# Mixer projections reordered, interleaved two pairs at a time and moved under the manual schedule, with rope, convolution and first-head work deferred to a side queue

A Trainium2 kernel in Tile, reviewed for correctness before it was run.

## The reference

~~~python
import math
import jax, jax.numpy as jnp
from jax import lax
import numpy as np
D_MODEL = 1024
BATCH = 1
SEQ = 1024
DEPTH = 1
CHUNK = 64
Q_BLOCK = 128
CONV_WIDTH = D_MODEL // 2
CONV_K = 3
DA_HEADS = 4
DA_HEAD_DIM = 64
DA_V_DIM = 2 * DA_HEAD_DIM
DA_QK_WIDTH = 2 * DA_HEADS * DA_HEAD_DIM
DA_V_WIDTH = DA_HEADS * DA_V_DIM
D_FF = 2816
ROPE_THETA = 10000.0
NORM_EPS = 1e-6
LAMBDA_STD = 0.1
IN_SPLITS = [CONV_WIDTH, CONV_WIDTH, CONV_WIDTH, DA_QK_WIDTH, DA_QK_WIDTH, DA_V_WIDTH, D_MODEL, D_MODEL]
IN_WIDTH = sum(IN_SPLITS)
kernel_name = "hybrid_conv_diffattn_macaron_block"
def rms_norm(x, g):
    xf = x.astype(jnp.float32)
    y = xf * lax.rsqrt(jnp.mean(xf * xf, axis=-1, keepdims=True) + NORM_EPS)
    return (y * g.astype(jnp.float32)).astype(x.dtype)
def swiglu(x, w_gate, w_up, w_down):
    return (jax.nn.silu(x @ w_gate) * (x @ w_up)) @ w_down
def rope_tables(seq, dim):
    inv_freq = 1.0 / (ROPE_THETA ** (jnp.arange(0, dim, 2, dtype=jnp.float32) / dim))
    ang = jnp.arange(seq, dtype=jnp.float32)[:, None] * inv_freq[None, :]
    return jnp.cos(ang)[:, None, :], jnp.sin(ang)[:, None, :]
def apply_rope(x, cos, sin):
    xf = x.astype(jnp.float32)
    x1, x2 = jnp.split(xf, 2, axis=-1)
    out = jnp.concatenate([x1 * cos - x2 * sin, x2 * cos + x1 * sin], axis=-1)
    return out.astype(x.dtype)
def short_gated_conv(xc, b_gate, c_gate, conv_w):
    z = c_gate * xc
    rhs = conv_w[:, None, :].astype(z.dtype)
    zc = lax.conv_general_dilated(z, rhs, window_strides=(1,), padding=[(CONV_K - 1, 0)],
                                  dimension_numbers=('NWC', 'WIO', 'NWC'),
                                  feature_group_count=z.shape[-1])
    return b_gate * zc
def diff_attention(q, k, v, lam):
    bsz, seq = q.shape[0], q.shape[1]
    nb = seq // Q_BLOCK
    scale = 1.0 / math.sqrt(DA_HEAD_DIM)
    k_chunk = jnp.arange(seq) // CHUNK
    qb = q.reshape(bsz, nb, Q_BLOCK, 2 * DA_HEADS, DA_HEAD_DIM).transpose(1, 0, 2, 3, 4)
    def block(args):
        q_blk, blk_idx = args
        s = jnp.einsum('bqhd,bkhd->bhqk', q_blk, k).astype(jnp.float32) * scale
        q_chunk = (blk_idx * Q_BLOCK + jnp.arange(Q_BLOCK)) // CHUNK
        mask = k_chunk[None, :] <= q_chunk[:, None]
        s = jnp.where(mask[None, None], s, -jnp.inf)
        p = jax.nn.softmax(s, axis=-1).reshape(bsz, DA_HEADS, 2, Q_BLOCK, seq)
        a = p[:, :, 0] - lam * p[:, :, 1]
        return jnp.einsum('bhqk,bkhe->bqhe', a.astype(v.dtype), v)
    o = lax.map(block, (qb, jnp.arange(nb)))
    return o.transpose(1, 0, 2, 3, 4).reshape(bsz, seq, DA_HEADS, DA_V_DIM)
def setup_inputs(seed: int = 0) -> dict:
    key = jax.random.key(seed)
    ks = jax.random.split(key, 24)
    f32 = jnp.float32
    def w(k, shape, fan_in):
        return jax.random.normal(k, shape, f32) * (fan_in ** -0.5)
    def gain(k, shape):
        return 1.0 + 0.02 * jax.random.normal(k, shape, f32)
    L = DEPTH
    return {
        "x": jax.random.normal(ks[0], (BATCH, SEQ, D_MODEL), f32),
        "norm_ffn1": gain(ks[1], (L, D_MODEL)),
        "ffn1_gate": w(ks[2], (L, D_MODEL, D_FF), D_MODEL),
        "ffn1_up": w(ks[3], (L, D_MODEL, D_FF), D_MODEL),
        "ffn1_down": w(ks[4], (L, D_FF, D_MODEL), D_FF),
        "norm_mix": gain(ks[5], (L, D_MODEL)),
        "w_in": w(ks[6], (L, D_MODEL, IN_WIDTH), D_MODEL),
        "b_gate": 0.01 * jax.random.normal(ks[7], (L, 2 * D_MODEL), f32),
        "conv_w": w(ks[8], (L, CONV_K, CONV_WIDTH), CONV_K),
        "w_conv_out": w(ks[9], (L, CONV_WIDTH, D_MODEL), CONV_WIDTH),
        "lambda_q1": LAMBDA_STD * jax.random.normal(ks[10], (L, DA_HEAD_DIM), f32),
        "lambda_k1": LAMBDA_STD * jax.random.normal(ks[11], (L, DA_HEAD_DIM), f32),
        "lambda_q2": LAMBDA_STD * jax.random.normal(ks[12], (L, DA_HEAD_DIM), f32),
        "lambda_k2": LAMBDA_STD * jax.random.normal(ks[13], (L, DA_HEAD_DIM), f32),
        "subln_g": gain(ks[14], (L, DA_V_DIM)),
        "w_attn_out": w(ks[15], (L, DA_V_WIDTH, D_MODEL), DA_V_WIDTH),
        "w_o": w(ks[16], (L, D_MODEL, D_MODEL), D_MODEL),
        "norm_ffn2": gain(ks[17], (L, D_MODEL)),
        "ffn2_gate": w(ks[18], (L, D_MODEL, D_FF), D_MODEL),
        "ffn2_up": w(ks[19], (L, D_MODEL, D_FF), D_MODEL),
        "ffn2_down": w(ks[20], (L, D_FF, D_MODEL), D_FF),
        "norm_final": gain(ks[21], (D_MODEL,)),
    }
def reference(x, norm_ffn1, ffn1_gate, ffn1_up, ffn1_down, norm_mix, w_in, b_gate, conv_w,
              w_conv_out, lambda_q1, lambda_k1, lambda_q2, lambda_k2, subln_g, w_attn_out, w_o,
              norm_ffn2, ffn2_gate, ffn2_up, ffn2_down, norm_final):
    bsz, seq, _ = x.shape
    cos, sin = rope_tables(seq, DA_HEAD_DIM)
    split_pts = list(np.cumsum(IN_SPLITS)[:-1])
    h = x
    for l in range(DEPTH):
        h = h + 0.5 * swiglu(rms_norm(h, norm_ffn1[l]), ffn1_gate[l], ffn1_up[l], ffn1_down[l])
        u = rms_norm(h, norm_mix[l])
        proj = u @ w_in[l]
        xc, bg, cg, q, k, v, g_conv, g_attn = jnp.split(proj, split_pts, axis=-1)
        y_conv = short_gated_conv(xc, bg, cg, conv_w[l]) @ w_conv_out[l]
        q = apply_rope(q.reshape(bsz, seq, 2 * DA_HEADS, DA_HEAD_DIM), cos, sin)
        k = apply_rope(k.reshape(bsz, seq, 2 * DA_HEADS, DA_HEAD_DIM), cos, sin)
        v = v.reshape(bsz, seq, DA_HEADS, DA_V_DIM)
        lambda_init = 0.8 - 0.6 * math.exp(-0.3 * l)
        lam = (jnp.exp(jnp.sum(lambda_q1[l].astype(jnp.float32) * lambda_k1[l].astype(jnp.float32)))
               - jnp.exp(jnp.sum(lambda_q2[l].astype(jnp.float32) * lambda_k2[l].astype(jnp.float32)))
               + lambda_init)
        o = diff_attention(q, k, v, lam)
        o = rms_norm(o, subln_g[l]) * (1.0 - lambda_init)
        y_attn = o.reshape(bsz, seq, DA_V_WIDTH) @ w_attn_out[l]
        g_conv = jax.nn.sigmoid(g_conv + b_gate[l, :D_MODEL])
        g_attn = jax.nn.sigmoid(g_attn + b_gate[l, D_MODEL:])
        h = h + (g_conv * y_conv + g_attn * y_attn) @ w_o[l]
        h = h + 0.5 * swiglu(rms_norm(h, norm_ffn2[l]), ffn2_gate[l], ffn2_up[l], ffn2_down[l])
    return rms_norm(h, norm_final)
_drawn_inputs = setup_inputs
def setup_inputs(seed=0):
    import zlib
    import numpy as np
    out = dict(_drawn_inputs(seed))
    spreads = {}
    factors = {'norm_ffn1': 4.77,
     'b_gate': 26.346,
     'lambda_q1': 200.0,
     'subln_g': 41.768,
     'norm_ffn2': 21.657,
     'norm_final': 20.915,
     'lambda_q2': 43.28,
     'lambda_k2': 8.0}
    for name, (base, spread) in spreads.items():
        noise = np.random.default_rng([zlib.crc32(name.encode()), seed]).standard_normal(out[name].shape)
        drawn = base * np.exp(spread * noise) if base else spread * noise
        out[name] = __import__('jax').numpy.asarray(drawn.astype(out[name].dtype))
    for name, factor in factors.items():
        out[name] = (out[name] * factor).astype(out[name].dtype)
    return out
~~~

## The kernel before

This version passed the check below.

Parts that the change does not touch are left out, as marked.

~~~python
import math
from collections import deque
from contextlib import ExitStack
import numpy as np
import concourse.bass as bass
import concourse.tile as tile
from concourse import mybir
from concourse._compat import with_exitstack
from concourse.masks import make_identity
F32 = mybir.dt.float32
F32R = mybir.dt.float32r
AF = mybir.ActivationFunctionType
ALU = mybir.AluOpType
AX = mybir.AxisListType
P = 128
SEQ = 1024
TH = 512
D = 1024
DFF = 2816
NFP = DFF // 256
NWP = 20
EPS = 1e-6
HEADS = 4
LAM_INIT = 0.8 - 0.6 * math.exp(-0.3 * 0)
NEG_BIG = -1.5e38
C_G1, C_GM, C_G2, C_GF = 0, 8, 16, 24
C_BG = 32
C_CW = 48
C_SUB = 60
C_N = 61
ORDER = (2, 1, 7, 6, 4, 5, 3)
A_STEPS = {7: (((0, 0), (0, 0), (1, 0), -1),), 6: (((0, 0), (1, 1), (0, 0), -1),), 5: (((1, 0), (1, 0), (1, 1), 1),)}
A_POST = {6: (((0, 1), (0, 1), (0, 0), -1),)}
A_USE = {1: (0, 0), 2: (0, 1), 3: (0, 1), 4: (1, 1), 5: (1, 0), 6: (0, 0), 7: (0, 0)}
B_STEPS = {7: (((0, 1), (1, 1), (0, 1), -1),), 6: (((0, 0), (0, 1), (0, 0), 1),),
           4: (((1, 0), (1, 0), (0, 0), -1),), 5: (((0, 0), (1, 1), (0, 0), -1),)}
B_USE = {1: (0, 0), 2: (1, 0), 3: (1, 1), 4: (1, 0), 5: (0, 0), 6: (0, 0), 7: (0, 1), 9: (0, 1)}
CHAIN = {2: "z", 1: "x", 7: "w", 6: "x", 4: "w", 5: "x", 3: "x"}
HEADS_OF = (2, 1, 7)
TAKES = {2: (0, 0), 1: (0, 0), 7: (1, 1), 6: (1, 0), 4: (1, 0), 5: (1, 1), 3: (0, 1)}
LAST = {(0, 0): 1, (1, 0): 4, (1, 1): 5, (0, 1): 3}
A_FIRST = {2: (0, 1), 1: (0, 0), 7: (1, 0), 6: (1, 1)}
C_FIRST = {2: (0, 0), 7: (1, 1), 6: (1, 0), 3: (0, 1)}
PLAIN = {(0, 0): 1, (1, 0): 2, (0, 1): 9, (1, 1): 3}
class Operands:
# ... lines 46 to 49 left out
    def plan(self, i):
        if i in self.left or i in self.made:
            return
        self.left[i] = deque()
        def first():
            self.left[i].extend(self.tiles(i))
        self.left[i].append(None)
        def step():
            l = self.left[i]
            if not l:
                return
            if l[0] is None:
                l.popleft()
                first()
            l.popleft()()
        for _ in range(self.pieces(i)):
            self.k.bg.append(step)
    def get(self, i):
        if i not in self.left and i not in self.made:
            self.plan(i)
        l = self.left[i]
        if l and l[0] is None:
            l.popleft()
            l.extend(self.tiles(i))
        while l:
            l.popleft()()
        return self.made[i]
class Blocks(Operands):
# ... lines 78 to 83 left out
    def tiles(self, i):
        k = self.k
        hi, lo = self.made[i] = (k.t("Q", [P, self.nk, TH], F32R), k.t("Q", [P, self.nk, TH], F32R))
        def one(c):
            for dst, a, b, sign in B_STEPS.get(i, ()):
                d, a, b = (self.q[x][t][:, c, :] for x, t in (dst, a, b))
                k.tt(d, a, b, ALU.add if sign > 0 else ALU.subtract)
            x, t = B_USE[i]
            k.split(self.q[x][t][:, c, :], hi[:, c], lo[:, c], key="b")
        return [lambda c=c: one(c) for c in range(self.nk)]
class Stream(Operands):
    def __init__(self, k, src, chunks):
# ... lines 96 to 103 left out
    def spans(self, x):
        j0, j1 = self.chunks[x[1]]
        return [slice(a, min(a + 2, j1 - j0)) for a in range(0, j1 - j0, 2)]
    def pieces(self, x):
        return len(self.spans(x))
    def tiles(self, x):
        k = self.k
        lo = self.raw.pop(x)
        hi = k.t("Q", list(lo.shape), F32R)
        self.made[x] = hi, lo
        return [lambda s=s: k.split(lo[:, s].bitcast(F32), hi[:, s], lo[:, s], key="b") for s in self.spans(x)]
class K:
    BUFS = {"Q": 19, "A": 4, "F": 4, "C": 10}
    AHEAD = 4
    BG = 4
    HP = 400
    def __init__(self, ctx, tc, io):
        self.tc = tc
        self.nc = tc.nc
        self.io = io
        self.n = 0
        ep = lambda **kw: ctx.enter_context(tc.tile_pool(**kw))
        self.sb = ep(name="sb", bufs=1)
        self.psum = ep(name="psum", bufs=1, space=bass.MemoryType.PSUM)
        self.dram = ep(name="dram", bufs=1, space=bass.MemoryType.DRAM)
        self.acc = {}
        self.queue = deque()
        self.bg = deque()
        self.rot = self.na = 0
        self.halves = deque()
        self.fixed = False
    def t(self, tag, shape, dtype=F32, bufs=None):
        self.n += 1
        return self.sb.tile(shape, dtype, tag=tag, name=f"{tag}_{self.n}", bufs=bufs or self.BUFS.get(tag, 1))
    def C(self, dtype=F32):
        return self.t("C", [P, TH], dtype)
    PS_BUFS = {"ps": 1, "sc": 2, "ot": 1, "at": 2}
    def ps(self, tag="ps"):
        self.n += 1
        w = SEQ if tag == "sc" else TH
        return self.psum.tile([P, w], F32, tag=tag, name=f"{tag}_{self.n}", bufs=self.PS_BUFS[tag])
    def psd(self):
        kind = ("sc", "at", "sc", "ps", "half", "ot", "half", "at")[self.rot % 8]
        self.rot += 1
        if kind == "half":
            return self.halves.popleft()
        r = self.ps(kind)
        if kind == "sc":
            self.halves.append(r[:, TH:])
            return r[:, :TH]
        return r
    def dt(self, name, shape):
        return self.dram.tile(shape, F32, tag=name, name=name)
    def submit(self, prep, run):
        self.queue.append((run, prep()))
        if len(self.queue) > self.AHEAD:
            self.step()
    def step(self):
        run, a = self.queue.popleft()
        run(a)
    def flush(self):
        while self.queue:
            self.step()
        self.rot, self.halves = 0, deque()
    def background(self, n=None):
        for _ in range(min(len(self.bg), n or self.BG)):
            self.bg.popleft()()
    def share(self, key, frac):
        a = self.acc.get(key, 0.0) + frac
        hit = a >= 1.0 - 1e-9
        self.acc[key] = a - 1.0 if hit else a
        return hit
    def tt(self, out, a, b, op, pool=0.0, key="tt"):
        e = self.nc.gpsimd if self.share(key, pool) else self.nc.vector
        e.tensor_tensor(out, a, b, op)
    def split(self, src, hi, lo, hi_act=1.0, lo_pool=0.0, key="s"):
        if self.share(key + "h", hi_act):
            self.nc.scalar.copy(hi, src)
        else:
            self.nc.vector.tensor_copy(hi, src)
        self.tt(lo, src, hi.bitcast(F32), ALU.subtract, lo_pool, key + "l")
    def a_sums(self, steps, get):
        for dst, a, b, sign in steps:
            self.tt(get(*dst), get(*a), get(*b), ALU.add if sign > 0 else ALU.subtract)
    def make_a(self, i, get, nk):
        self.na += 1
        o = self.t("AF"[self.na % 2], [P, 2, nk, P], F32R)
        self.split(get(*A_USE[i]), o[:, 0], o[:, 1], key="a")
        return o
    def mm3(self, ps, a, b, nk, first=True):
        hi, lo = b
        mm = lambda *x, **kw: self.nc.tensor.matmul(*x, skip_group_check=True, **kw)
        for k in range(nk):
            mm(ps, a[:, 0, k], hi[:, k], start=first and k == 0, stop=False)
            mm(ps, a[:, 0, k], lo[:, k], start=False, stop=False)
            mm(ps, a[:, 1, k], hi[:, k], start=False, stop=k == nk - 1)
# ... lines 200 to 203 left out
    def pair_jobs(self, raw, B, done, single=None):
        nc = self.nc
        C, bank = {}, {}
        def job(n, i):
            def prep():
                get = lambda o, k: raw[:, o, 4 * k : 4 * k + 4, :]
                self.a_sums(A_STEPS.get(i, ()), get)
                a = self.make_a(i, get, 4)
                self.a_sums(A_POST.get(i, ()), get)
                return a
            def run(a):
                b = B.get(i)
                if i in HEADS_OF:
                    bank[CHAIN[i]] = self.psd()
                ps = bank[CHAIN[i]]
                self.mm3(ps, a, b, 4, i in HEADS_OF)
                if n + 1 < len(ORDER):
                    B.plan(ORDER[n + 1])
                self.background()
                o, t = TAKES[i]
                if (o, t) not in C and LAST[o, t] == i and single is not None:
                    single(o, t, ps)
                    return
                if (o, t) not in C:
                    C[o, t] = self.C()
                    nc.scalar.copy(C[o, t], ps)
                else:
                    nc.vector.tensor_tensor(C[o, t], C[o, t], ps, ALU.add)
                if LAST[o, t] == i:
                    done(o, t, C[o, t])
            return prep, run
        return [job(n, i) for n, i in enumerate(ORDER)]
    def plain_jobs(self, raws, B, dones):
        made, acc = {}, {}
        def job(x, o, t, n, kk):
            def prep():
                if t == 0:
                    self.na += 1
                    a = made[x, o, kk] = self.t("AF"[self.na % 2], [P, 2, 4, P], F32R)
                    self.split(raws[x][:, o, 4 * kk : 4 * kk + 4, :], a[:, 0], a[:, 1], key="pa")
                return made[x, o, kk]
            def run(a):
                hi, lo = B.get(PLAIN[kk, t])
                if n == 0:
                    acc[x, o, t] = self.psd()
                ps = acc[x, o, t]
                mm = self.nc.tensor.matmul
                for q in range(4):
                    mm(ps, a[:, 0, q], hi[:, q], start=n == q == 0, stop=False)
                    mm(ps, a[:, 0, q], lo[:, q], start=False, stop=False)
                    mm(ps, a[:, 1, q], hi[:, q], start=False, stop=n == 1 and q == 3)
                self.background()
                if n == 1:
# ... lines 257 to 259 left out
            return prep, run
        return [job(x, o, t, n, kk) for t in range(2) for n, kk in enumerate((t, 1 - t)) for x in range(len(raws)) for o in range(2)]
    def two(self, a, b):
        return [x for ab in zip(a, b) for x in ab]
    def res(self, nks, W, B, key, h, scale, done, ahead=None, pre=None):
        nc = self.nc
        bank = {}
        steps = [(i, c) for i in ORDER for c in range(len(nks))]
        end = len(nks) - 1
        def job(m, i, c, j):
            nk = nks[c]
            get = lambda o, k: W(o, k, c)[:, :nk, j * P : (j + 1) * P]
            both = lambda o, k: W(o, k, c)[:, :nk, j * P : (j + 2) * P]
            def prep():
                if m == 0 and j == 0:
                    B.get(key(i, c))
                if j == 0 and m + 1 < len(steps):
                    B.plan(key(*steps[m + 1]))
                if j % 2 == 0:
                    self.a_sums(A_STEPS.get(i, ()), both)
                a = self.make_a(i, get, nk)
                if j % 2:
                    self.a_sums(A_POST.get(i, ()), lambda o, k: W(o, k, c)[:, :nk, (j - 1) * P : (j + 1) * P])
                return a
            def run(a):
                b = B.get(key(i, c))
                if m == j == 0:
                    self.fixed = True
                if c == 0 and i in HEADS_OF:
                    if CHAIN[i] == "x":
                        if j % 2 == 0:
# ... lines 291 to 294 left out
                ps = bank[CHAIN[i], j]
                self.mm3(ps, a, b, nk, c == 0 and i in HEADS_OF)
                self.background(2 if i in (2, 1, 7, 6) else None)
                if c < end:
                    return
                o, t = TAKES[i]
                hs = h[o][t][:, j, :]
                nc.vector.scalar_tensor_tensor(hs, ps, scale, hs, ALU.mult, ALU.add)
                if i == 4:
                    done(0, 0, j)
                if LAST[o, t] == i != 1:
                    done(o, t, j)
                if m == len(steps) - 1 and j == 3:
                    self.fixed, self.rot, self.halves = False, 0, deque()
            return prep, run
        for m, (i, c) in enumerate(steps):
            if ahead is not None:
                for x in range(2) if m == 0 else (1,):
                    if m + x < len(steps):
                        ahead(*steps[m + x])
            if (i, c) == (5, end) and pre is not None:
                pre()
            for j in range(4):
                self.submit(*job(m, i, c, j))
    def add_square(self, st, t, sq):
# ... lines 320 to 323 left out
        if st[t][1] == 1:
            self.nc.vector.scalar_tensor_tensor(a, a, D * EPS / P, sq, ALU.add, ALU.add)
        else:
            self.tt(a, a, sq, ALU.add)
# ... lines 328 to 358 left out
    def ffn_in(self, raws, B, wg, wu, gd, j0=0):
        nc = self.nc
        for j in range(j0, NFP):
            rg, ru = raws
            G = {}
# ... lines 364 to 396 left out
    CH = ((0, 3), (3, 7), (7, 11))
    def ffn_out(self, hsrc, gd, wd, done, pre=None):
        nc = self.nc
        h = done.h = [[None, None], [None, None]]
        B = Stream(self, gd, self.CH)
        W = {}
# ... lines 403 to 459 left out
class Start:
# ... lines 461 to 484 left out
    WARM = 20
# ... lines 486 to 515 left out
    def mm(self, x, o, t, kk):
# ... lines 517 to 523 left out
        for q in range(4):
            for n, (y, z) in enumerate(((0, hi), (0, lo), (1, hi))):
                k.nc.tensor.matmul(ps, a[:, y, q], z[:, q], start=kk == q == n == 0, stop=kk == 1 and q == 3 and n == 2)
    def ev(self, x, o, t):
        k, nc = self.k, self.k.nc
# ... lines 529 to 533 left out
        else:
            g = self.G[o, t]
            k.tt(g, g, c, ALU.mult)
            k.finished(self.G, o, t, self.gd, 0)
    def run(self, load):
        k = self.k
        XO = [(0, 0), (0, 1), (1, 0), (1, 1)]
        B = self.B.get
# ... lines 542 to 564 left out
        self.squares(1, 1)
        raws = load()
        self.mm(1, 0, 0, 1)
        self.ev(0, 0, 0)
# ... lines 569 to 588 left out
        self.B.plan(7)
        return raws
class FinishMix(Finish):
    def __init__(self, k, gcol, spill):
# ... lines 593 to 595 left out
        super().apply(t, a, b)
        if (a, t) in self.ud:
            self.k.nc.sync.dma_start(self.ud[a, t][:, b, :], self.B.q[a][t][:, b, :])
class FinishOut(Finish):
    def apply(self, t, a, b):
        super().apply(t, a, b)
        self.k.nc.sync.dma_start(self.k.io["out"][a, t, :, b, :], self.B.q[a][t][:, b, :])
    def after(self, t):
        pass
class Mixer:
    def __init__(self, k):
        self.k = k
        d = k.dt
        self.qk = {(w, p): d(f"qk{w}{p}", [4, 64, SEQ]) for w in "qk" for p in range(2)}
        self.vd = [d(f"vd{h}", [P, SEQ]) for h in range(HEADS)]
        self.yd = [[d(f"yd{a}{t}", [P, 2, TH]) for t in range(2)] for a in range(2)]
        self.od = [[d(f"od{a}{t}", [P, 2, TH]) for t in range(2)] for a in range(2)]
        self.gd = [[d(f"gd{w}{j}", [P, 4, TH]) for j in range(4)] for w in range(2)]
        self.zd = [d(f"zd{j}", [P, SEQ]) for j in range(4)]
    def constants(self):
        k, nc = self.k, self.k.nc
        self.ident = k.t("ident", [P, P])
        make_identity(nc, self.ident)
        mm = k.C()
        nc.gpsimd.memset(mm[:, 0:192], 0.0)
        nc.gpsimd.memset(mm[0:1, 0:64], 1.0)
        nc.gpsimd.memset(mm[0:1, 128:192], NEG_BIG)
        self.mask = k.t("msk", [P, 192], F32R)
        nc.vector.tensor_copy(self.mask, mm[:, 0:192])
        lam = k.C()
        lv = k.C()[:, 0:256]
        nc.sync.dma_start(lv, k.io["lambdas"])
        nc.vector.tensor_tensor(lam[:, 0:64], lv[:, 0:64], lv[:, 64:128], ALU.mult)
        nc.vector.tensor_tensor(lam[:, 64:128], lv[:, 128:192], lv[:, 192:256], ALU.mult)
        ls = k.t("lams", [P, 4])
        nc.vector.tensor_reduce(ls[:, 0:2], lam[:, 0:128].rearrange("p (a b) -> p a b", b=64), AX.X, ALU.add)
        nc.scalar.activation(ls[:, 2:4], ls[:, 0:2], AF.Exp)
        self.nlam = k.t("nlam", [P, 1])
        nc.vector.tensor_tensor(self.nlam, ls[:, 3:4], ls[:, 2:3], ALU.subtract)
        nc.vector.tensor_scalar(self.nlam, self.nlam, LAM_INIT, None, ALU.subtract)
        self.gsub = k.t("gsub", [P, 1])
        nc.vector.tensor_scalar(self.gsub, k.cst[:, C_SUB : C_SUB + 1], -(1.0 - LAM_INIT), None, ALU.mult)
    def rope_done(self, which, p):
        k, nc = self.k, self.k.nc
        X = {}
        def done(o, t, c):
            X[o, t] = c
            if (1 - o, t) not in X:
                return
            x1, x2 = X[0, t], X[1, t]
            cos, sin = self.cs[:, 0, t * TH : (t + 1) * TH], self.cs[:, 1, t * TH : (t + 1) * TH]
            b, d = k.C(), k.C()
            tt = k.tt
            tt(b, x2, sin, ALU.mult)
            tt(d, x1, sin, ALU.mult)
            tt(x1, x1, cos, ALU.mult)
            tt(x2, x2, cos, ALU.mult)
            tt(x1, x1, b, ALU.subtract)
            tt(x2, x2, d, ALU.add)
            dst = self.qk[which, p]
            for hh, x in ((0, x1), (1, x2)):
                for c4 in range(4):
                    nc.sync.dma_start(dst[c4, 32 * hh : 32 * hh + 32, t * TH : (t + 1) * TH], x[32 * c4 : 32 * c4 + 32, :])
        return done
    def v_done(self, p):
        def done(o, t, c):
            self.k.nc.sync.dma_start(self.vd[2 * p + o][:, t * TH : (t + 1) * TH], c)
        return done
    def conv_done(self, j):
        k, nc = self.k, self.k.nc
        X, Z = {}, {}
        def done(o, t, c):
            X[o, t] = c
            if (1 - o, t) not in X:
                return
            z = Z[t] = k.t("C", [P, TH + 2])
            k.tt(z[:, 2:], X[1, t], X[0, t], ALU.mult)
            if len(Z) < 2:
                return
            nc.gpsimd.memset(Z[0][:, 0:2], 0.0)
            nc.vector.tensor_copy(Z[1][:, 0:2], Z[0][:, TH:])
            w = lambda a: k.cst[:, C_CW + 3 * j + a : C_CW + 3 * j + a + 1]
            for th in range(2):
                zc, z = X[0, th], Z[th]
                nc.scalar.mul(zc, z[:, 2:], w(2))
                nc.vector.scalar_tensor_tensor(zc, z[:, 1 : TH + 1], w(1), zc, ALU.mult, ALU.add)
                nc.vector.scalar_tensor_tensor(zc, z[:, 0:TH], w(0), zc, ALU.mult, ALU.add)
                nc.sync.dma_start(self.zd[j][:, th * TH : (th + 1) * TH], zc)
        return done
    def bg_done(self, jp):
        k, nc = self.k, self.k.nc
        def done(o, t, c):
            zc = k.C()
            nc.sync.dma_start(zc, self.zd[2 * jp + o][:, t * TH : (t + 1) * TH])
            k.tt(c, c, zc, ALU.mult)
            nc.sync.dma_start(self.yd[jp][t][:, o, :], c)
        return done
    def gate_bias(self, w, j, o):
        c = C_BG + 8 * w + j + 4 * o
        return self.k.cst[:, c : c + 1]
    def gate_done(self, w, j):
        k, nc = self.k, self.k.nc
        def done(o, t, c):
            if w == 0:
                nc.scalar.activation(c, c, AF.Sigmoid, bias=self.gate_bias(w, j, o))
            nc.sync.dma_start(self.gd[w][j][:, 2 * o + t, :], c)
        return done
    PAIRS = ([("g", 0, j) for j in range(4)]
             + [("k", 0), ("q", 0), ("v", 0), ("k", 1), ("q", 1), ("v", 1)]
             + [("c", 0), ("c", 1), ("b", 0), ("c", 2), ("c", 3), ("b", 1)]
             + [("g", 1, j) for j in range(4)])
    def loads(self):
        k = self.k
        r = [k.load_raw(k.io["w_in"][0]), k.load_raw(k.io["w_in"][1])]
        self.cs = k.t("Q", [P, 2, SEQ])
        k.nc.sync.dma_start(self.cs, k.io["rope"])
        return r
    def done(self, idx):
        pr = self.PAIRS[idx]
        return {"k": lambda: self.rope_done("k", pr[1]), "q": lambda: self.rope_done("q", pr[1]),
                "v": lambda: self.v_done(pr[1]), "c": lambda: self.conv_done(pr[1]),
                "b": lambda: self.bg_done(pr[1]), "g": lambda: self.gate_done(pr[1], pr[2])}[pr[0]]()
    def head(self, h):
        k, nc = self.k, self.k.nc
        p, c0 = h // 2, 2 * (h % 2)
        kst = k.t("Q", [P, 2, SEQ], F32R)
        v = k.t("Q", [P, 2, 8, P], F32R)
        self.kv[h] = (kst, v)
        for s in range(2):
            kds = []
            for a in range(2):
                kd = k.C()
                for r in range(2):
                    nc.sync.dma_start(kd[64 * r : 64 * r + 64, :], self.qk["k", p][c0 + s][:, a * TH : (a + 1) * TH])
                kds.append(kd)
            yield
            for a, kd in enumerate(kds):
                ks = kst[:, s, a * TH : (a + 1) * TH]
                nc.scalar.copy(ks, kd)
                nc.gpsimd.tensor_tensor(ks[64:128], kd[64:128], ks[64:128].bitcast(F32), ALU.subtract)
                yield
        vraws = []
        for a in range(2):
            vraws.append(k.C())
            nc.sync.dma_start(vraws[a], self.vd[h][:, a * TH : (a + 1) * TH])
        yield
        for a, vraw in enumerate(vraws):
            tp = k.ps("at")
            for b in range(4):
# ... lines 745 to 748 left out
    def load_q(self, h, qp):
# ... lines 750 to 756 left out
        nc.scalar.copy(qs[:, 0], qraw)
        nc.gpsimd.tensor_tensor(qs[:, 1], qraw, qs[:, 0].bitcast(F32), ALU.subtract)
    def score(self, h, qp, qb, s):
        k, nc = self.k, self.k.nc
# ... lines 761 to 763 left out
        for a in range(0, n, TH):
            w = min(TH, n - a)
            for hl in range(2):
                nc.tensor.matmul(sc[:, a : a + w], qs[:, hl, s, qb * P : (qb + 1) * P], kst[:, s, a : a + w],
                                 start=hl == 0, stop=hl == 1 and a + w < n)
        nc.tensor.matmul(sc[:, n - 64 : n], self.mask[:, 0:128], self.mask[:, 128:192], start=False, stop=True)
        self.sc[h, qp, qb, s] = sc[:, :n]
    def peak(self, h, qp, qb, s):
        k, nc = self.k, self.k.nc
        sc = self.sc[h, qp, qb, s]
        if s == 0:
            self.e[h, qp, qb] = k.t("Q", [P, 2, SEQ]), k.t("sm", [P, 8], bufs=4)
        sm = self.e[h, qp, qb][1]
        nc.vector.tensor_reduce(sm[:, s : s + 1], sc, AX.X, ALU.max)
# ... lines 778 to 789 left out
    def combine(self, h, qp, qb):
# ... lines 791 to 794 left out
        nc.vector.tensor_tensor(sm[:, 7:8], sm[:, 7:8], self.nlam, ALU.mult)
        nc.vector.scalar_tensor_tensor(e[:, 0, :n], e[:, 1, :n], sm[:, 7:8], e[:, 0, :n], ALU.mult, ALU.add)
    def turn(self, h, qp, i):
        k, nc = self.k, self.k.nc
# ... lines 799 to 801 left out
        for b in range(2):
            for qb in range(2):
                if not (i == qp and b == 1 and qb == 0):
                    e = self.e[h, qp, qb][0]
                    nc.tensor.transpose(tp[:, b, qb], e[:, 0, (2 * i + b) * P : (2 * i + b + 1) * P], self.ident)
# ... lines 807 to 820 left out
    def av(self, h, qp, i):
# ... lines 822 to 829 left out
        for b in range(2):
            f = 1 if i == qp and b == 1 else 0
            for m, (x, y) in enumerate(((0, 0), (0, 1), (1, 0))):
                nc.tensor.matmul(ot[:, f * P :], v[:, x, 2 * i + b], at[:, y, b, f:].rearrange("p q n -> p (q n)"),
                                 start=i == 0 and b == 0 and m == 0, stop=i == qp and b == 1 and m == 2)
    def result(self, h, qp):
        k, nc = self.k, self.k.nc
        osb = k.C()[:, :256]
        nc.scalar.activation(osb, self.ot.pop((h, qp)), AF.Copy)
        q0 = (qp % 2) * 256
        nc.sync.dma_start(self.od[h // 2][qp // 2][:, h % 2, q0 : q0 + 256], osb)
    def settle(self):
        if self.ready is not None:
            self.ready()
            self.ready = None
    def attend(self, fill, late):
        self.tp, self.at, self.ot = {}, {}, {}
        units = [(h, qp) for h in range(HEADS) for qp in (range(4) if h % 2 == 0 else range(3, -1, -1))]
        for i, _ in enumerate(self.head(0)):
            if i in self.FIRST:
                fill()
        for _ in self.load_q(*units[0]):
            pass
        empty = iter(())
        nxt = empty
        last = None
        for n in range(len(units) + 2):
            u = units[n] if n < len(units) else None
            p = units[n - 1] if 0 < n <= len(units) else None
            on = lambda f, x, *a: f(*x, *a) if x is not None else None
            ql = self.load_q(*units[n + 1]) if n + 1 < len(units) else empty
            if n % 4 == 1 and n // 4 + 1 < HEADS:
                nxt = self.head(n // 4 + 1)
            next(nxt, None)
            if n >= 13:
                next(late, None)
            next(ql, None)
            on(self.score, u, 0, 0)
            self.settle()
            fill()
            on(self.peak, u, 0, 0)
            on(self.expo, u, 0, 0)
# ... lines 872 to 880 left out
            on(self.scaled, u, 0)
            fill()
            next(nxt, None)
            if n >= 13:
                next(late, None)
            on(self.score, u, 1, 0)
            self.settle()
# ... lines 888 to 890 left out
            on(self.expo, u, 1, 0)
            if p is not None and p[1] > 0:
                self.av(*p, 0)
            fill()
            next(ql, None)
            on(self.score, u, 1, 1)
            self.settle()
# ... lines 898 to 902 left out
            on(self.scaled, u, 1)
            if p is not None and p[1] > 1:
                self.av(*p, 1)
            fill()
            on(self.turn, p, 3)
            on(self.turned, p, 3)
            self.settle()
            if p is not None and p[1] > 2:
                self.av(*p, 2)
            on(self.combine, u, 1)
            next(nxt, None)
            if n >= 13:
                next(late, None)
            last = p
    def plain(self, idxs, f):
        k, nc = self.k, self.k.nc
        H = {(0, 0): f.B.get(1), (1, 0): f.B.get(2), (1, 1): f.B.get(3)}
# ... lines 920 to 928 left out
        def weights(i, o):
# ... lines 930 to 932 left out
            for kk in range(2):
                a = k.t("F", [P, 2, 4, P], F32R)
                k.split(raw[i][:, o, 4 * kk : 4 * kk + 4, :], a[:, 0], a[:, 1], 1.0, 0.5, "pw")
                r.append(a)
            return r
        ws = weights(*todo[0])
        yield
        for n, (i, o) in enumerate(todo):
            a = ws
            _, w, j = self.PAIRS[i]
            for t in range(2):
                self.settle()
                ps = k.ps()
                c = 0
                for kk in range(2) if t == 0 else (1, 0):
                    hi, lo = H[kk, t]
                    for q in range(4):
# ... lines 950 to 958 left out
                        if q % 2:
                            yield
                if t == 0 and n + 1 < len(todo):
                    ws = weights(*todo[n + 1])
                if t == 1 and o == 0 and i + 1 in idxs:
                    raw[i + 1] = k.load_raw(k.io["w_in"][i + 1])
        self.settle()
# ... lines 966 to 971 left out
    def merge(self, w, yq, wsrc, m):
# ... lines 973 to 988 left out
        else:
            seq = [(x, t) for t in (1, 0) for x in todo]
        ws = {x: weights(n, *x) for n, x in enumerate(todo[:2])}
        for n, ((j, o), t) in enumerate(seq):
            g = gates(j, o, t)
            a = ws[j, o]
# ... lines 995 to 997 left out
            for kk in range(4):
# ... lines 999 to 1001 left out
                for x, y in ((0, 0), (0, 1), (1, 0)):
                    nc.tensor.matmul(ps, a[:, x, kk], b[:, y, kk % 2], start=c == 0, stop=c == 11)
                    c += 1
            if len(ws) < 8 and (w == 1 or n % 4 > 1):
                ws[todo[len(ws)]] = weights(len(ws), *todo[len(ws)])
            ms = m[o][t][:, j]
            if w == 0:
                def ready(ms=ms, ps=ps, g=g):
                    nc.scalar.copy(ms, ps)
                    nc.gpsimd.tensor_tensor(ms, ms, g, ALU.mult)
                self.ready = ready
                if self.dense:
                    self.settle()
            else:
                nc.vector.tensor_tensor(g, ps, g, ALU.mult)
                k.tt(ms, ms, g, ALU.add)
            yield
    NPLAIN = 4
    FIRST = (4, 5, 6, 7)
    def run(self, raws, f, load_h, done, pre):
        k, nc, io = self.k, self.k.nc, self.k.io
        B = f.B
        self.kv, self.qs, self.e, self.sc = {}, {}, {}, {}
        self.ready, self.dense = None, False
        raws = list(raws)
        ns = NWP - self.NPLAIN
        def project(jobs):
            for n, (p, r) in enumerate(jobs):
                if n == 2 and len(raws) < ns:
                    raws.append(k.load_raw(io["w_in"][len(raws)]))
                k.submit(p, r)
        project(k.plain_jobs(raws[:2], B, [self.done(0), self.done(1)]))
        for idx in range(2, ns):
            project(k.pair_jobs(raws[idx], B, self.done(idx)))
        k.flush()
        ET = mybir.EngineType
        with k.tc.manual_schedule(engines={ET.PE, ET.DVE, ET.Activation, ET.Pool}):
            m = [[k.t("Q", [P, 4, TH]) for t in range(2)] for a_ in range(2)]
            yq = [[None, None], [None, None]]
            def values():
                for t in range(2):
                    for a in range(2):
                        yq[a][t] = k.t("Q", [P, 2, 2, TH], F32R)
                        y = [k.C(), k.C()]
                        for j in range(2):
                            nc.sync.dma_start(y[j], self.yd[a][t][:, j])
                        yield
                        for j in range(2):
                            k.split(y[j], yq[a][t][:, 0, j], yq[a][t][:, 1, j], 1.0, 1.0, "y")
            oq = [[None, None], [None, None]]
            def normed():
                Y = {}
                for t in (1, 0):
                    Y[t] = k.t("Q", [P, 4, TH])
                    for a in range(2):
                        nc.sync.dma_start(Y[t][:, 2 * a : 2 * a + 2], self.od[a][t])
                for t in (1, 0):
# ... lines 1059 to 1061 left out
                    for i in range(4):
                        sq = k.C()
                        nc.scalar.activation(sq, Y[t][:, i], AF.Square)
                        pss.append(k.psd())
                        nc.tensor.matmul(pss[i], k.ones, sq, start=True, stop=True)
                        yield
# ... lines 1068 to 1073 left out
            def filling():
                yield from self.plain(range(ns, NWP), f)
                for _ in late:
                    pass
                yield from self.merge(0, yq, io["w_conv_out"], m)
            late = values()
            fill = filling()
            next(fill)
            self.attend(lambda: next(fill, None), late)
            self.settle()
        self.dense = True
        k.rot, k.halves = 0, deque()
        for _ in normed():
            next(fill, None)
            next(fill, None)
        for _ in fill:
            pass
        for _ in self.merge(1, oq, io["w_attn_out"], m):
            pass
        W = {}
        for o, kk in A_FIRST.values():
            W[o, kk] = k.t("Q", [P, 4, TH])
            nc.sync.dma_start(W[o, kk], io["w_o"][kk, o])
        done.h = load_h()
        Bm = Blocks(k, 4)
        Bm.q = m
        k.res([4], lambda o, kk, c: W[o, kk], Bm, lambda i, c: i, done.h, 1.0, done, None, pre)
@with_exitstack
def block_kernel(ctx, tc, io):
    k = K(ctx, tc, io)
    quads = lambda name: [[k.dt(f"{name}{o}{t}", [P, 4, TH]) for t in range(2)] for o in range(2)]
    gquads = lambda name: {i: k.dt(f"{name}{i}", [P, NFP, TH]) for i in ORDER}
    h1d, h2d = quads("h1d"), quads("h2d")
    g1d, g2d = gquads("g1d"), gquads("g2d")
    xq = [[io["x"][o, t] for t in range(2)] for o in range(2)]
    raws = {}
    k.setup()
    ET = mybir.EngineType
    with tc.manual_schedule(engines={ET.PE, ET.DVE, ET.Activation, ET.Pool}):
        f = Start(k, xq, io["ffn1_gate"][0], io["ffn1_up"][0], g1d)
        r = f.run(lambda: [k.load_raw(io[n][1]) for n in ("ffn1_gate", "ffn1_up")])
    k.ffn_in(r, f.B, io["ffn1_gate"], io["ffn1_up"], g1d, 1)
    f = FinishMix(k, C_GM, h1d)
    mix = Mixer(k)
    mix.constants()
    k.ffn_out(xq, g1d, io["ffn1_down"], f, lambda: raws.update(m=mix.loads()))
    f2 = Finish(k, C_G2, h2d)
    mix.run(raws["m"], f, lambda: k.load_h(h1d), f2,
            lambda: raws.update(f2=k.ffn_loads(io["ffn2_gate"], io["ffn2_up"])))
    k.ffn_in(raws["f2"], f2.B, io["ffn2_gate"], io["ffn2_up"], g2d)
    f = FinishOut(k, C_GF, None)
    k.ffn_out(h2d, g2d, io["ffn2_down"], f)
    k.flush()
    k.background(100)
def _pairs(w, cols):
    kt = w.shape[0] // P
    a = w.reshape(kt, P, -1, P)[:, :, cols]
    a = a.reshape(kt, P, len(cols) // 2, 2, P)
    return np.ascontiguousarray(a.transpose(2, 1, 3, 0, 4))
def _quads(w):
# ... lines 1134 to 1138 left out
def _rope():
# ... lines 1140 to 1143 left out
    return np.stack([np.tile(cos.T, (4, 1)), np.tile(sin.T, (4, 1))], axis=1)
# ... lines 1145 to 1160 left out
def kernel(**inputs):
# ... lines 1162 to 1191 left out
    io = {n: nc.dram_tensor(f"in_{n}", a.shape, F32, kind="ExternalInput").ap() for n, a in arrays.items()}
    io["out"] = nc.dram_tensor("out_0", (2, 2, P, 4, TH), F32, kind="ExternalOutput").ap()
# ... lines 1194 to 1200 left out
~~~

## The change

The mixer's projection pairs now run two at a time through `k.two`, so that two sets of PSUM chains alternate and the tensor engine waits less on drains. Rope products, convolution halves and gating go to a `slow` queue, and `aside` emits one entry after each pair job. The `b` projections move ahead of the `c` projections, so each convolution half loads its gate from `bd` and writes `yd` directly. The first attention head's loads are spread over the last projections, and the whole loop sits under `manual_schedule`.

~~~diff
--- before.py
+++ after.py
@@ -128,8 +128,9 @@
         self.dram = ep(name="dram", bufs=1, space=bass.MemoryType.DRAM)
         self.acc = {}
         self.queue = deque()
         self.bg = deque()
+        self.slow = deque()
         self.rot = self.na = 0
         self.halves = deque()
         self.fixed = False
     def t(self, tag, shape, dtype=F32, bufs=None):
@@ -164,8 +165,11 @@
     def flush(self):
         while self.queue:
             self.step()
         self.rot, self.halves = 0, deque()
+    def aside(self, n=1):
+        for _ in range(min(len(self.slow), n)):
+            self.slow.popleft()()
     def background(self, n=None):
         for _ in range(min(len(self.bg), n or self.BG)):
             self.bg.popleft()()
     def share(self, key, frac):
@@ -230,8 +234,9 @@
                 else:
                     nc.vector.tensor_tensor(C[o, t], C[o, t], ps, ALU.add)
                 if LAST[o, t] == i:
                     done(o, t, C[o, t])
+                self.aside()
             return prep, run
         return [job(n, i) for n, i in enumerate(ORDER)]
     def plain_jobs(self, raws, B, dones):
         made, acc = {}, {}
@@ -610,9 +615,9 @@
         self.vd = [d(f"vd{h}", [P, SEQ]) for h in range(HEADS)]
         self.yd = [[d(f"yd{a}{t}", [P, 2, TH]) for t in range(2)] for a in range(2)]
         self.od = [[d(f"od{a}{t}", [P, 2, TH]) for t in range(2)] for a in range(2)]
         self.gd = [[d(f"gd{w}{j}", [P, 4, TH]) for j in range(4)] for w in range(2)]
-        self.zd = [d(f"zd{j}", [P, SEQ]) for j in range(4)]
+        self.bd = [[d(f"bd{a}{t}", [P, 2, TH]) for t in range(2)] for a in range(2)]
     def constants(self):
         k, nc = self.k, self.k.nc
         self.ident = k.t("ident", [P, P])
         make_identity(nc, self.ident)
@@ -645,18 +650,21 @@
             x1, x2 = X[0, t], X[1, t]
             cos, sin = self.cs[:, 0, t * TH : (t + 1) * TH], self.cs[:, 1, t * TH : (t + 1) * TH]
             b, d = k.C(), k.C()
             tt = k.tt
-            tt(b, x2, sin, ALU.mult)
-            tt(d, x1, sin, ALU.mult)
-            tt(x1, x1, cos, ALU.mult)
-            tt(x2, x2, cos, ALU.mult)
-            tt(x1, x1, b, ALU.subtract)
-            tt(x2, x2, d, ALU.add)
             dst = self.qk[which, p]
-            for hh, x in ((0, x1), (1, x2)):
-                for c4 in range(4):
-                    nc.sync.dma_start(dst[c4, 32 * hh : 32 * hh + 32, t * TH : (t + 1) * TH], x[32 * c4 : 32 * c4 + 32, :])
+            def products():
+                tt(b, x2, sin, ALU.mult)
+                tt(d, x1, sin, ALU.mult)
+                tt(x1, x1, cos, ALU.mult)
+            def sums():
+                tt(x2, x2, cos, ALU.mult)
+                tt(x1, x1, b, ALU.subtract)
+                tt(x2, x2, d, ALU.add)
+                for hh, x in ((0, x1), (1, x2)):
+                    for c4 in range(4):
+                        nc.sync.dma_start(dst[c4, 32 * hh : 32 * hh + 32, t * TH : (t + 1) * TH], x[32 * c4 : 32 * c4 + 32, :])
+            k.slow.extend((products, sums))
         return done
     def v_done(self, p):
         def done(o, t, c):
             self.k.nc.sync.dma_start(self.vd[2 * p + o][:, t * TH : (t + 1) * TH], c)
@@ -674,22 +682,24 @@
                 return
             nc.gpsimd.memset(Z[0][:, 0:2], 0.0)
             nc.vector.tensor_copy(Z[1][:, 0:2], Z[0][:, TH:])
             w = lambda a: k.cst[:, C_CW + 3 * j + a : C_CW + 3 * j + a + 1]
-            for th in range(2):
-                zc, z = X[0, th], Z[th]
+            def half(th):
+                zc, z, b = X[0, th], Z[th], k.C()
+                nc.sync.dma_start(b, self.bd[j // 2][th][:, j % 2])
                 nc.scalar.mul(zc, z[:, 2:], w(2))
                 nc.vector.scalar_tensor_tensor(zc, z[:, 1 : TH + 1], w(1), zc, ALU.mult, ALU.add)
                 nc.vector.scalar_tensor_tensor(zc, z[:, 0:TH], w(0), zc, ALU.mult, ALU.add)
-                nc.sync.dma_start(self.zd[j][:, th * TH : (th + 1) * TH], zc)
+                def gated():
+                    k.tt(zc, zc, b, ALU.mult)
+                    nc.sync.dma_start(self.yd[j // 2][th][:, j % 2], zc)
+                k.slow.append(gated)
+            k.slow.extend((lambda: half(0), lambda: half(1)))
         return done
     def bg_done(self, jp):
         k, nc = self.k, self.k.nc
         def done(o, t, c):
-            zc = k.C()
-            nc.sync.dma_start(zc, self.zd[2 * jp + o][:, t * TH : (t + 1) * TH])
-            k.tt(c, c, zc, ALU.mult)
-            nc.sync.dma_start(self.yd[jp][t][:, o, :], c)
+            nc.sync.dma_start(self.bd[jp][t][:, o, :], c)
         return done
     def gate_bias(self, w, j, o):
         c = C_BG + 8 * w + j + 4 * o
         return self.k.cst[:, c : c + 1]
@@ -699,11 +709,11 @@
             if w == 0:
                 nc.scalar.activation(c, c, AF.Sigmoid, bias=self.gate_bias(w, j, o))
             nc.sync.dma_start(self.gd[w][j][:, 2 * o + t, :], c)
         return done
-    PAIRS = ([("g", 0, j) for j in range(4)]
-             + [("k", 0), ("q", 0), ("v", 0), ("k", 1), ("q", 1), ("v", 1)]
-             + [("c", 0), ("c", 1), ("b", 0), ("c", 2), ("c", 3), ("b", 1)]
+    PAIRS = ([("g", 0, 0), ("g", 0, 1), ("g", 0, 2), ("k", 0), ("g", 0, 3), ("q", 0)]
+             + [("b", 0), ("k", 1), ("b", 1), ("q", 1), ("v", 0), ("c", 0)]
+             + [("v", 1), ("c", 1), ("c", 2), ("c", 3)]
              + [("g", 1, j) for j in range(4)])
     def loads(self):
         k = self.k
         r = [k.load_raw(k.io["w_in"][0]), k.load_raw(k.io["w_in"][1])]
@@ -844,11 +854,10 @@
             self.ready = None
     def attend(self, fill, late):
         self.tp, self.at, self.ot = {}, {}, {}
         units = [(h, qp) for h in range(HEADS) for qp in (range(4) if h % 2 == 0 else range(3, -1, -1))]
-        for i, _ in enumerate(self.head(0)):
-            if i in self.FIRST:
-                fill()
+        for _ in self.first:
+            fill()
         for _ in self.load_q(*units[0]):
             pass
         empty = iter(())
         nxt = empty
@@ -1016,9 +1025,8 @@
                 nc.vector.tensor_tensor(g, ps, g, ALU.mult)
                 k.tt(ms, ms, g, ALU.add)
             yield
     NPLAIN = 4
-    FIRST = (4, 5, 6, 7)
     def run(self, raws, f, load_h, done, pre):
         k, nc, io = self.k, self.k.nc, self.k.io
         B = f.B
         self.kv, self.qs, self.e, self.sc = {}, {}, {}, {}
@@ -1026,17 +1034,21 @@
         raws = list(raws)
         ns = NWP - self.NPLAIN
         def project(jobs):
             for n, (p, r) in enumerate(jobs):
-                if n == 2 and len(raws) < ns:
+                if n in (2, 4) and len(raws) < ns:
                     raws.append(k.load_raw(io["w_in"][len(raws)]))
                 k.submit(p, r)
         project(k.plain_jobs(raws[:2], B, [self.done(0), self.done(1)]))
-        for idx in range(2, ns):
-            project(k.pair_jobs(raws[idx], B, self.done(idx)))
-        k.flush()
         ET = mybir.EngineType
         with k.tc.manual_schedule(engines={ET.PE, ET.DVE, ET.Activation, ET.Pool}):
+            self.first = self.head(0)
+            for idx in range(2, ns, 2):
+                if idx == ns - 4:
+                    k.slow.extend([lambda: next(self.first, None)] * 7)
+                project(k.two(*(k.pair_jobs(raws[i], B, self.done(i)) for i in (idx, idx + 1))))
+            k.flush()
+            k.aside(100)
             m = [[k.t("Q", [P, 4, TH]) for t in range(2)] for a_ in range(2)]
             yq = [[None, None], [None, None]]
             def values():
                 for t in range(2):
~~~

## The check

The check is the build for the chip, then a run in the instruction-level simulator with its race detector on. The run must end, and the outputs must be finite and agree with the reference within bounds. The ways it can end:

A. it passes
B. a data race: two accesses to the same memory (SBUF, PSUM or DRAM) that nothing orders, a PSUM bank conflict among them
C. a semaphore race: a wait that different increments can meet, or an increment or clear that is not ordered with a wait and can change what the wait sees
D. deadlock or hang: instructions wait on each other for ever, whether the build finds the cycle, the simulator stops, or the run times out
E. NaN or inf turns up in an output or on the way
F. wrong values: finite, but they differ from the reference by more than the check allows
G. a read of memory that was never written or still holds another tile's data, or an access out of bounds
H. the build refuses the kernel: no space, an operand or instruction that the hardware rules do not allow, or a check of the builder such as low-precision accumulation
I. the chip stops the program with an error

## The review, before the run

**Q slots (19), the least trusted place.** Under `manual_schedule` PE, DVE, Activation and Pool keep program order. A tile whose first write finds no slot therefore stops its engine there.

`project` now prefetches at `n in (2, 4)`, so two current raws and two prefetched raws are live. `load_raw` is not shown. The Q budget, and the lack of SBUF room for another 8 KB tag, say raws are Q tiles.

Steady state is 14 block tiles + `cs` + 4 raws = 19, which fits exactly. The first double (idx 2, 3) is tighter, because the raw `q` blocks are still alive:
- By the end of the plain jobs blocks 1, 2, 9, 3 and 7 have been made. Block 9 dies with them, leaving 8 tiles.
- With four `q` tiles, `cs` and raws 2–5, that makes 17. Raws 4 and 5 are written after block 7 in code order.
- Block 6 brings it to 19. `q[0][1]` is then dead, giving 18.
- Block 4 is planned in the first i=6 run and needs `hi` and `lo`, so 20.

At that run (job 6), prep has been emitted only through job 10. Raw 2 still owes its i=3 prep, and raw 3 owes i=5 and i=3. Those ACT and DVE instructions follow block 4's `lo` write.
- `q[0][0]` and `q[1][1]` wait for block 5, and `q[1][0]` is being read by block 4 itself.
- `cs` waits for later rope work, and blocks 1, 2, 3, 6 and 7 are read by later matmuls.
- PE can finish the second i=6 job, then needs block 4.

Nothing ahead of the blocked DVE write frees a Q slot, so this is a cycle that the build finds. The old loop had two fewer raws and ran outside the manual schedule.

**Side queue drain.** `aside` fixes its count once: `range(min(len(self.slow), n))`. A `half` appends `gated` while it runs.
- The last c2 job leaves `[h1, g0]`.
- The last c3 job adds two halves and pops c2's `h1`, leaving `[g0c2, h0c3, h1c3, g1c2]`.
- `k.aside(100)` runs exactly those four, and `g0c3` and `g1c3` stay queued.

The only other callers of `aside` are pair jobs, and the next of those should come in the second feed-forward. `values()` thus reads `yd[1][t][:, 1]` before anything writes it. If the build got through, this would be a read of unwritten DRAM, probably seen as NaN. It also pins four of ten C slots through attention. This is an independent fault, but it needs a built kernel to show.

**C slots.** At c3's last drain ten tiles are live: two `vraws`, c2's two outputs, `Z[1]` and `b`, and c3's two `X[0]` tiles, `X[1,1]` and `Z[0]`. c3's `Z[1]` is the eleventh. The next PE work appears to be the transposes of the first `vraw`, which need no DVE work, so that slot should come free. This is tight but probably not a cycle.

**Checked and found safe.**
- `bd[j // 2][th][:, j % 2]` matches what `bg_done` writes, `bd[jp][t][:, o, :]`. Pairs b0 and b1 (idx 6, 8) precede every c.
- `yd` indices are the same as before.
- Closures: `products`, `sums` and `gated` capture per-call locals, and `half` captures per-pair `X` and `Z`. There is no late-binding error.
- Rope arithmetic keeps its order: `x1` is multiplied by cos only after `d` has read it, and `x2` only after `b` has read it.
- `head(0)`: seven `next` calls stop just after the `vraws` loads. The seventh runs in idx 12's first i=1 job, after v0 has written `vd[0]`; `qk["k", 0]` is older.
- kst at idx 12: 14 + 4 raws + 1 = 19, with `cs` already released.
- PSUM: two pairs open six chains per double, within the eight-place rotation that also covers the halves of `sc`.
- The host packing of `w_in` is not shown. It is assumed to follow `PAIRS`.

Chances: A 3%, B 2%, C 1%, D 64%, E 11%, F 3%, G 13%, H 2%, I 1%.

Forecast: D

## The result

The version deadlocked.

~~~text
DeadlockException: Deadlock detected!
Tile Q_634_5332 (needed by I-5335, InstTensorTensor from kernel.py::182) is waiting for a slot of tag 'Q' of pool 'sb' (bufs=19); all of that tag's slots are held by Q_516_4334, Q_518_4339, Q_535_4472, Q_536_4473, Q_538_4494, Q_539_4495, Q_543_4508, Q_555_4611, Q_577_4830, Q_582_4873, Q_592_4943, Q_593_4944, Q_597_4990, Q_598_4991, Q_610_5147, Q_615_5187, Q_627_5282, Q_628_5283, Q_633_5331.
If the tiles on a line above must be live at the same time, raise bufs= for their tag or give some of them another tag.
  line 1206, in kernel: with tile.TileContext(nc, schedule_with_timeline_sim=True) as tc:
~~~

## The repair

A later version passed the same check. Against the failing version:

~~~diff
--- before.py
+++ after.py
@@ -160,20 +160,20 @@
         if len(self.queue) > self.AHEAD:
             self.step()
     def step(self):
         run, a = self.queue.popleft()
         run(a)
     def flush(self):
         while self.queue:
             self.step()
         self.rot, self.halves = 0, deque()
-    def aside(self, n=1):
-        for _ in range(min(len(self.slow), n)):
+    def aside(self, n=None):
+        for _ in range(min(len(self.slow), n or (2 if len(self.slow) > 3 else 1))):
             self.slow.popleft()()
     def background(self, n=None):
         for _ in range(min(len(self.bg), n or self.BG)):
             self.bg.popleft()()
     def share(self, key, frac):
         a = self.acc.get(key, 0.0) + frac
         hit = a >= 1.0 - 1e-9
         self.acc[key] = a - 1.0 if hit else a
         return hit
@@ -686,46 +686,43 @@
             def half(th):
                 zc, z, b = X[0, th], Z[th], k.C()
                 nc.sync.dma_start(b, self.bd[j // 2][th][:, j % 2])
                 nc.scalar.mul(zc, z[:, 2:], w(2))
                 nc.vector.scalar_tensor_tensor(zc, z[:, 1 : TH + 1], w(1), zc, ALU.mult, ALU.add)
                 nc.vector.scalar_tensor_tensor(zc, z[:, 0:TH], w(0), zc, ALU.mult, ALU.add)
                 def gated():
                     k.tt(zc, zc, b, ALU.mult)
                     nc.sync.dma_start(self.yd[j // 2][th][:, j % 2], zc)
-                k.slow.append(gated)
+                k.slow.appendleft(gated)
             k.slow.extend((lambda: half(0), lambda: half(1)))
         return done
     def bg_done(self, jp):
         k, nc = self.k, self.k.nc
         def done(o, t, c):
             nc.sync.dma_start(self.bd[jp][t][:, o, :], c)
         return done
     def gate_bias(self, w, j, o):
         c = C_BG + 8 * w + j + 4 * o
         return self.k.cst[:, c : c + 1]
     def gate_done(self, w, j):
         k, nc = self.k, self.k.nc
         def done(o, t, c):
             if w == 0:
                 nc.scalar.activation(c, c, AF.Sigmoid, bias=self.gate_bias(w, j, o))
             nc.sync.dma_start(self.gd[w][j][:, 2 * o + t, :], c)
         return done
-    PAIRS = ([("g", 0, 0), ("g", 0, 1), ("g", 0, 2), ("k", 0), ("g", 0, 3), ("q", 0)]
-             + [("b", 0), ("k", 1), ("b", 1), ("q", 1), ("v", 0), ("c", 0)]
-             + [("v", 1), ("c", 1), ("c", 2), ("c", 3)]
+    PAIRS = ([("g", 0, j) for j in range(4)]
+             + [("b", 0), ("k", 0), ("b", 1), ("q", 0), ("c", 0), ("v", 0)]
+             + [("c", 1), ("k", 1), ("c", 2), ("q", 1), ("c", 3), ("v", 1)]
              + [("g", 1, j) for j in range(4)])
     def loads(self):
         k = self.k
-        r = [k.load_raw(k.io["w_in"][0]), k.load_raw(k.io["w_in"][1])]
-        self.cs = k.t("Q", [P, 2, SEQ])
-        k.nc.sync.dma_start(self.cs, k.io["rope"])
-        return r
+        return [k.load_raw(k.io["w_in"][0]), k.load_raw(k.io["w_in"][1])]
     def done(self, idx):
         pr = self.PAIRS[idx]
         return {"k": lambda: self.rope_done("k", pr[1]), "q": lambda: self.rope_done("q", pr[1]),
                 "v": lambda: self.v_done(pr[1]), "c": lambda: self.conv_done(pr[1]),
                 "b": lambda: self.bg_done(pr[1]), "g": lambda: self.gate_done(pr[1], pr[2])}[pr[0]]()
     def head(self, h):
         k, nc = self.k, self.k.nc
         p, c0 = h // 2, 2 * (h % 2)
         kst = k.t("Q", [P, 2, SEQ], F32R)
@@ -744,19 +741,19 @@
                 nc.scalar.copy(ks, kd)
                 nc.gpsimd.tensor_tensor(ks[64:128], kd[64:128], ks[64:128].bitcast(F32), ALU.subtract)
                 yield
         vraws = []
         for a in range(2):
             vraws.append(k.C())
             nc.sync.dma_start(vraws[a], self.vd[h][:, a * TH : (a + 1) * TH])
         yield
         for a, vraw in enumerate(vraws):
-            tp = k.ps("at")
+            tp = k.ps("at") if h else k.psd()
             for b in range(4):
                 nc.tensor.transpose(tp[:, b * P : (b + 1) * P], vraw[:, b * P : (b + 1) * P], self.ident)
             src = tp.rearrange("p (b n) -> p b n", n=P)
             k.split(src, v[:, 0, 4 * a : 4 * a + 4], v[:, 1, 4 * a : 4 * a + 4], 1.0, 0.0, "v")
             yield
     def load_q(self, h, qp):
         k, nc = self.k, self.k.nc
         p, c0 = h // 2, 2 * (h % 2)
         qraw = k.t("C", [P, 2, 256])
@@ -1033,27 +1030,33 @@
         self.ready, self.dense = None, False
         raws = list(raws)
         ns = NWP - self.NPLAIN
         def project(jobs):
             for n, (p, r) in enumerate(jobs):
                 if n in (2, 4) and len(raws) < ns:
                     raws.append(k.load_raw(io["w_in"][len(raws)]))
                 k.submit(p, r)
         project(k.plain_jobs(raws[:2], B, [self.done(0), self.done(1)]))
+        doubles = lambda idx: project(k.two(*(k.pair_jobs(raws[i], B, self.done(i)) for i in (idx, idx + 1))))
+        doubles(2)
         ET = mybir.EngineType
         with k.tc.manual_schedule(engines={ET.PE, ET.DVE, ET.Activation, ET.Pool}):
             self.first = self.head(0)
-            for idx in range(2, ns, 2):
-                if idx == ns - 4:
-                    k.slow.extend([lambda: next(self.first, None)] * 7)
-                project(k.two(*(k.pair_jobs(raws[i], B, self.done(i)) for i in (idx, idx + 1))))
+            for idx in range(4, ns, 2):
+                if idx == 4:
+                    self.cs = k.t("Q", [P, 2, SEQ])
+                    nc.sync.dma_start(self.cs, io["rope"])
+                if idx == ns - 2:
+                    k.slow.extend([lambda: next(self.first, None)] * 9)
+                doubles(idx)
             k.flush()
-            k.aside(100)
+            while k.slow:
+                k.aside()
             m = [[k.t("Q", [P, 4, TH]) for t in range(2)] for a_ in range(2)]
             yq = [[None, None], [None, None]]
             def values():
                 for t in range(2):
                     for a in range(2):
                         yq[a][t] = k.t("Q", [P, 2, 2, TH], F32R)
                         y = [k.C(), k.C()]
                         for j in range(2):
                             nc.sync.dma_start(y[j], self.yd[a][t][:, j])
~~~

## Which parts matter

Each of these was run through the same check:

- the repair without its part at lines 169 to 170 (from `def aside(self, n=1):`) of the failing version: passed the check
- the repair without its part at lines 695 to 695 (from `k.slow.append(gated)`) of the failing version: passed the check
- the repair without its part at lines 719 to 722 (from `r = [k.load_raw(k.io["w_in"][0]), k.load_raw(k.io["w_in"][1])]`) of the failing version: passed the check
- the repair without its part at lines 753 to 753 (from `tp = k.ps("at")`) of the failing version: passed the check
- only the part of the repair at lines 1042 to 1050 (from `ET = mybir.EngineType`) of the failing version: deadlocked ("DeadlockException: Deadlock detected! / Tile at_835_7032 (needed by I-7033, InstMatmult from kernel.py::755) is waiting for a slot of tag 'at' of pool 'psum' (bufs=2); all of that tag's slots are held by at_826_6970, at_833_7017. / If the tiles on a line above must be live at the same time, raise bufs= for their tag or give some of them another tag.")
- only the part of the repair at lines 169 to 170 (from `def aside(self, n=1):`) of the failing version: deadlocked, as before

## Why

The first double of `for idx in range(2, ns, 2):` needs twenty Q slots at one point, there are nineteen, and under `manual_schedule` nothing can free one.

The change keeps two current raws and, through `if n in (2, 4)`, two prefetched ones. Jobs alternate between pairs, so in order they are 2a, 2b, 1a, 1b, 7a, 7b, 6a, 6b, 4a, 4b, 5a, 5b, 3a, 3b, numbered 0 to 13. With `AHEAD = 4`, job 6 runs after the prep of job 10 is emitted. That run plans block 4, and `self.background()` emits its four pieces.

Live then are:
- blocks 1, 2, 3, 7 and 6, ten tiles
- three `q` tiles (`q[0][1]` is dead)
- `cs`
- raws 2 to 5
- block 4's `hi`

That is nineteen, and `lo` is the twentieth.

The tool's list has this shape: five consecutive-number pairs, eight singles, and Q_633 just before the waiter Q_634. Line 182 is the `tensor_tensor` in `tt`. I-5335 is three numbers past Q_634's suffix. That fits a block with one `B_STEPS` entry: step, `hi` copy, `lo` subtract.

In code order the waiter comes first. Raw 2's last reader is the prep of job 12, and raw 3's remaining readers are the preps of jobs 11 and 13. Raws 4 and 5 were loaded earlier and are read only in the next double. `q[0][0]` and `q[1][1]` wait for block 5, and `q[1][0]` is read by block 4 itself. The later matmuls and rope work hold the rest. The preps run on the same in-order Activation and DVE streams, behind the blocked DVE write. That closes the cycle.

**The repair.** The part at lines 1042 to 1050 removes this wait. Run alone, it no longer reported Q but stopped on tag `at`. In that run `loads` still created `cs`, and the old `PAIRS` still had `("k", 0)` at idx 3, so the early `cs` still had a reader in the first double. The demand at block 4 was therefore still twenty. What differed there was `doubles(2)` standing before the `with`, where preps may move ahead of the blocked write. That is a cure, since `bufs` is unchanged.

The full repair also loads `cs` at `idx == 4` and moves the first rope pair to idx 5. By count, block 4's `lo` is then the nineteenth tile. Block 5 also reaches nineteen, since raw 2 is already dead. Deferring `cs` with the new order, under manual order throughout, is not run.

The repair passed without each of the `aside`, `appendleft`, `loads` and `tp` parts, and `aside` alone deadlocked as before. None of the four is needed for this fault.

**Not settled.** The part alone also moves `head(0)`'s two transposing steps into the projections (`* 9`), and it stopped at line 755, a transpose in `head`. Which other part prevents that wait is not shown. `PAIRS` was never removed or tried on its own.

A second fault follows from the code but is not run. `aside` fixes its count at entry while `half` appends. `k.aside(100)` would leave c3's two `gated` entries unrun before `values()` reads `yd`. `while k.slow: k.aside()`, in the same repair part, closes it.

## On a chip

The build stops, so this version puts no program on a chip. If the order were emitted anyway, the DVE would wait for a slot that cannot be freed before its own later instructions have run, and it would hang. This rests on the code's order and on the Trainium skill's "PSUM — Partial Sum Buffer" page, which calls the VectorE and ScalarE queues strictly first-in first-out.

## The review in hindsight

The review was right in letter and mechanism. The deciding step was "Block 4 is planned in the first i=6 run and needs `hi` and `lo`, so 20", joined to the observation that preps had been emitted only through job 10, so the raws' last reads stand behind the blocked write. The tool's list fits the predicted make-up: five full block pairs, one `hi`, and eight single tiles for three `q` tiles, `cs` and four raws.

That raws carry tag Q was an inference, since `load_raw` is left out. It was stated as such, and the shape of the list agrees with it, though the names do not say which tile is which.

The `k.aside(100)` finding was rightly kept apart as a fault that needs a built kernel to show. The repair's draining loop addresses it, but no run isolates it. There is no real flaw in the deciding argument.

## What to carry to other kernels

When two streams of work are interleaved, recount every shared tag at its fullest point, with both sets of current and prefetched tiles, and in the first round too, where older tiles are still alive. Under a fixed schedule, check that no reader that must finish to free the slot stands behind the waiting first write in its engine's order, or depends on work that does. Work moved into a fixed-order region loses the reordering that may have made a tight pool workable: here, the repair part that moves one round back outside cleared the Q wait.
